# A change to a kernel

A Trainium2 kernel in raw Bass. Each change is traced through the code before it is run; then its result is given, and at the end why.

## The inputs

From the reference program:

~~~python
D_MODEL = 1024
BATCH = 1
SEQ = 512
DEPTH = 1
DEC_BATCH = 8
DEC_SEQ = 4
PAST_LEN = 1024
PAGE_SIZE = 128
S5_WIDTH = D_MODEL // 2
S5_GROUP = 16
S5_GROUPS = S5_WIDTH // S5_GROUP
S5_STATE = 64
N_HEADS = 8
HEAD_DIM = 64
ATT_WIDTH = N_HEADS * HEAD_DIM
IDX_HEADS = 8
IDX_DIM = 32
TOPK_MAX = 256
Q_BLOCK = 128
N_BUCKETS = 32
MAX_DISTANCE = 128
D_FF = 2816
EPS = 1e-6
IN_SPLITS = (S5_WIDTH, ATT_WIDTH, ATT_WIDTH, ATT_WIDTH, IDX_HEADS * IDX_DIM, IDX_DIM, IDX_HEADS, D_MODEL, D_MODEL)
D_IN = sum(IN_SPLITS)
kernel_name = 'hybrid_s5_dsa_macaron_step'
~~~

The reference program's inputs, by name, type and shape:

~~~text
x_prompt: float32 [1, 512, 1024]
x_sample: float32 [8, 4, 1024]
cache_k: float32 [1, 80, 128, 8, 64]
cache_v: float32 [1, 80, 128, 8, 64]
cache_kidx: float32 [1, 80, 128, 32]
state_s5_re: float32 [1, 8, 32, 64]
state_s5_im: float32 [1, 8, 32, 64]
page_table: int32 [8, 8]
g_ffn1: float32 [1, 1024]
w_ffn1_in: float32 [1, 1024, 5632]
w_ffn1_out: float32 [1, 2816, 1024]
g_mix: float32 [1, 1024]
w_in: float32 [1, 1024, 4392]
s5_lam_re: float32 [1, 32, 64]
s5_lam_im: float32 [1, 32, 64]
s5_log_dt: float32 [1, 32]
s5_b_re: float32 [1, 32, 64, 16]
s5_b_im: float32 [1, 32, 64, 16]
s5_c_re: float32 [1, 32, 16, 64]
s5_c_im: float32 [1, 32, 16, 64]
s5_d: float32 [1, 512]
w_s5_glu: float32 [1, 512, 2048]
w_att_proj: float32 [1, 512, 1024]
rel_bias: float32 [32, 8]
w_out: float32 [1, 1024, 1024]
g_ffn2: float32 [1, 1024]
w_ffn2_in: float32 [1, 1024, 5632]
w_ffn2_out: float32 [1, 2816, 1024]
g_final: float32 [1024]
~~~

## The kernel

This version passes the check below. Parts that the changes do not touch are left out, as marked.

~~~python
from contextlib import ExitStack
import math
import numpy as np
import concourse.bass as bass
from concourse import mybir
F32 = mybir.dt.float32
F32R = mybir.dt.float32r
BF16 = mybir.dt.bfloat16
I32 = mybir.dt.int32
ALU = mybir.AluOpType
ACT = mybir.ActivationFunctionType
AX = mybir.AxisListType
P = 128
D = 1024
DK = D // P
SEQ, NB, NS = 512, 8, 4
NT = SEQ + NB * NS
HALF = NT // 2
FF = 2816
FK = FF // P
HEADS, HD = 8, 64
IH, ID = 8, 32
TOPK_P, TOPK_S = SEQ // 4, 256
PAST, PAGE = 1024, 128
NPAGE = PAST // PAGE
NKEY = PAST + NB * NS
G, GC, ST = 32, 16, 64
GP = G // 2
CH = 8
NC = SEQ // CH
UC = NC + NB
NBKT = 32
EPS = 1e-6
MASK = -1e30
TAKEN = -3e38
C_U, C_Q, C_K, C_V, C_QI = 0, 512, 1024, 1536, 2048
NQI = IH * ID + ID + IH
C_GS, C_GA = C_QI + NQI, C_QI + NQI + D
# ... lines 39 to 67 left out
def build(nc, t, out):
    ctx = ExitStack()
    with ctx:
        def sb(name, shape, dt=F32):
            return ctx.enter_context(nc.sbuf_tensor(name, shape, dt))
# ... lines 73 to 76 left out
        hT = sb("hT", [P, DK, NT])
        biasmem = sb("biasmem", [P, HEADS * SEQ + NKEY])
# ... lines 79 to 81 left out
        kiT = sb("kiT", [P, NT])
        sg = sb("sg", [P, 2, NT])
        rstd = sb("rstd", [P, NT])
        ki4 = sb("ki4", [P, 5, 4, ID])
        qis = sb("qis", [P, NB, IH, NS])
        qbd = sb("qbd", [P, 4, NB, HEADS * NS])
        ident = sb("ident_sb", [P, P])
        caus = sb("caus", [P, P])
        ones = sb("ones", [P, P])
        gains = sb("gains", [P, 4, DK])
        epsc = sb("epsc", [P, 1])
        wtok = sb("wtok", [P, 4, IH])
        s0 = sb("s0", [P, 2, NB, GP])
# ... lines 95 to 97 left out
        pt_sb = sb("pt_sb", [1, NB * NPAGE], I32)
        ps = ctx.enter_context(nc.psum_tensor("ps", [P, 8, 512], F32))
# ... lines 100 to 109 left out
        hn = sb("hn", [P, DK, NT])
        wslot = sb("wslot", [P, 2, DK * NQI])
# ... lines 112 to 117 stand in the diff
        qT, kT = qkT[:, 0], qkT[:, 1]
# ... lines 119 to 122 left out
        gain_rows = idxm[0:4 * DK, 1984:1984 + P]
        yre = biasmem[:, 0:2304].rearrange("p (g k i) -> p g k i", g=GP, k=9)
        yim = biasmem[:, 2304:4608].rearrange("p (g k i) -> p g k i", g=GP, k=9)
# ... lines 126 to 133 left out
        uT = uv[:, 1, 0:4 * NT].rearrange("p (t n) -> p t n", t=4)
# ... lines 135 to 141 left out
        bbar = early[:, 1024:1536].rearrange("p (c g j) -> p c g j", c=2, g=GP)
        craw = early[:, 1536:2560].rearrange("p (c t n) -> p c t n", c=2, t=4)
        cT = early[:, 2560:3072].rearrange("p (c g i) -> p c g i", c=2, g=GP)
        s0raw = early[:, 3072:3328].rearrange("p (c n) -> p c n", c=2)
# ... lines 146 to 153 left out
        fin_t = ki4[:, :, :, :].rearrange("p a b c -> p (a b c)")[:, 0:512]
# ... lines 155 to 164 left out
        def v(k):
# ... lines 166 to 172 stand in the diff
        pexp = big[:, base + 1024:base + 2048].rearrange("p (b n) -> p b n", b=2)
        pT = big[:, base + 2048:base + 3072].rearrange("p (b n) -> p b n", b=2)
        ao = big[:, base + 3072:base + 4096].rearrange("p (b n) -> p b n", b=2)
# ... lines 176 to 189 stand in the diff
        ptS = big[:, base + 2112:base + 2112 + 9 * P].rearrange("p (k n) -> p k n", k=9)
# ... lines 191 to 202 left out
        rbexp = wflat[:, 4416:4544]
        tok_row_f = wslot[0:32, 0, 2048:2304].rearrange("p (g n) -> p g n", g=2)
        gaw = big[:, 8448:8448 + 2 * DK * P].rearrange("p (b k n) -> p b k n", b=2, k=DK)
        v_rows = vtok.rearrange("p a n -> p (a n)")
        ga_s = [qT[:, i, :] for i in range(4)] + [v_rows[:, NT * i:NT * i + NT] for i in range(3)] + [idxm[:, 1584:1584 + NT]]
        attw = wflat[:, 0:4 * D].rearrange("p (k n) -> p k n", k=4)
        fin_mix = biasmem[:, 0:2 * NT].rearrange("p (b n) -> p b n", b=2)
        out_part = biasmem[:, 2 * NT:4 * NT].rearrange("p (b n) -> p b n", b=2)
        running = (None, rstd, rstd, biasmem[:, 4 * NT:5 * NT])
        squares = kvtok[:, :, :, :].rearrange("p a b c -> p (a b c)")[:, 0:DK * NT].rearrange("p (k n) -> p k n", k=DK)
        ytok = xmem[:, 0:5 * D].rearrange("p (t d) -> p t d", t=5)
        scr_shift = nc.dram_tensor("scr_shift", [HEADS, 16, 640], F32, kind="Internal").ap()
        scr_u = nc.dram_tensor("scr_u", [CH, 4, P, NC], F32, kind="Internal").ap()
        scr_us = nc.dram_tensor("scr_us", [NS, 4, P, NB], F32, kind="Internal").ap()
        s = {n: sem(n) for n in (
            "gain_row_in", "oh_in", "caus_in", "gains_in", "par_in", "pt_in", "sample_const_in", "sample_onehot_in",
# ... lines 219 to 227 stand in the diff
            "pow_done", "prep_done", "input_mats_turned", "input_mats_out", "lag_kernels", "lag_kernels_out",
# ... lines 229 to 246 left out
        w_ready = [sem(f"w_ready{i}") for i in range(2)]
        kv_in = [[sem(f"kv_in{i}_{q}") for i in range(4)] for q in ("first", "last")]
        LAYERS = [("idx", 1, 1), ("u", 4, 1), ("q", 4, 1), ("kv", 4, 1), ("gs", 8, 1), ("glu", 8, 2)]
        first_tile, slot_base, n_, sl_ = {}, {}, 0, [0, 0]
        for name, cnt, d_ in LAYERS:
# ... lines 252 to 255 left out
        EV0 = 1
# ... lines 257 to 269 left out
        def in_parts(which, f0, m):
# ... lines 271 to 283 stand in the diff
                for i in range(cnt):
                    step(i // 2, i % 2, i)
# ... lines 286 to 300 left out
        MM0 = 1
        ALLT = n_
        ACT_PAGES = 6
# ... lines 304 to 335 stand in the diff
                    with sp.Fori(0, steps) as i:
                        for j in range(4):
                            sp.wait_ge(s["lo_done"], i * 4 + (u0 + j + FE0 - 3))
                            if kind == "in":
                                c0 = P * (f0 + j // 2) + FF * (j % 2)
# ... lines 341 to 350 left out
            sp.wait_ge(s["evac"], EV0 + first_tile["u"])
# ... lines 352 to 364 left out
# ... lines 365 to 370 stand in the diff
                sp.dma_start(out[n + "_sample"][0].rearrange("b s h d -> (b s) (h d)"), a[0:32, 4, :]).then_inc(s["kv_out"], 16)
            sp.wait_ge(s["fin_ev"], 1)
            for c, n in enumerate(("s5_re", "s5_im")):
# ... lines 374 to 382 stand in the diff
            sp.wait_ge(s["kv_used"], 4 + 32)
            sp.wait_ge(s["ga_mm"], 16)
            w_out = rows("w_out")
            with sp.Fori(0, 2) as i:
                for j in range(4):
                    sp.wait_ge(s["lo_done"], i * 4 + (FFN_UNITS + j + FE0 - 3))
                    sp.dma_start(wraw[:, j, :, :], w_out[:, :, bass.ds(i * (4 * P) + j * P, P)]).then_inc(raw_in[j], 16)
# ... lines 390 to 399 left out
        def _(pe):
            def acc(dst, pairs, **kw):
                for k, (a, b) in enumerate(pairs):
                    ins = pe.matmul(dst, a, b, start=(k == 0), stop=(k == len(pairs) - 1), **kw)
                return ins
            def slot_block(slot, k, m=P):
                return wslot[:, slot, k * P:k * P + m]
            def norm_sum(k, b=0):
                pe.wait_ge(s["sum_done"], (DK - 1) * k)
# ... lines 409 to 425 stand in the diff
# ... lines 426 to 432 left out
            def turn_x(k):
# ... lines 434 to 441 left out
                ins.then_inc(s["x_turned"], 1)
            def turn_outputs_matrix():
                pe.wait_ge(s["par_in"], 16 * 13)
# ... lines 445 to 452 stand in the diff
# ... lines 453 to 458 left out
                    def body(k):
                        if k == m - 1:
                            pe.wait_ge(s["act_ready"], count)
# ... lines 462 to 502 left out
            pe.sem_inc(s["mm_done"], MM0)
# ... lines 504 to 522 left out
            for k in range(2):
# ... lines 524 to 537 stand in the diff
                    pe.wait_ge(s["sqrt_done"], 1)
# ... lines 539 to 544 left out
            def idx_body(i, slot, n, ready):
# ... lines 546 to 557 left out
                acc(ps[0:8, b + 3, 256:288], [(w[:, k, 288:296], hn[:, k, SEQ:NT]) for k in range(DK)]).then_inc(s["mm_done"], 1)
            tiles(pe, "idx", idx_body)
            for r in range(4):
                if r >= 2:
# ... lines 562 to 571 stand in the diff
            def turn_tok(b, src):
                for tt in range(5):
                    m = P if tt < 4 else 32
# ... lines 575 to 599 stand in the diff
            for q in range(4):
                for g4 in range(4):
                    gp = 4 * q + g4
# ... lines 603 to 618 left out
            pe.wait_ge(s["evac"], EV0 + first_tile["gs"])
# ... lines 620 to 678 left out
                          start=True, stop=True, tile_position=(0, 32 * (b % 4))).then_inc(s["sample_logits"], 1)
            turn_pages(0)
            for both in range(NB // 2):
# ... lines 682 to 688 left out
                if both % 2:
                    g = both // 2
                    pe.wait_ge(s["sample_relu"], g + 1)
# ... lines 692 to 698 stand in the diff
                n = first_tile[layer] + i
                slot = n % 2
                if x % 2 == 0 and part == 0:
                    pe.wait_ge(w_ready[slot], slot_base[layer][slot] + (i // 2 + 1) * 16 * (1 if layer == "gs" else 2))
# ... lines 703 to 747 left out
            for x in range(34):
# ... lines 749 to 757 left out
# ... lines 758 to 768 stand in the diff
                n = 8 * g + i
                for half in range(2):
                    pe.wait_ge(kv_in[half][i % 4], 32 * (4 * g + i // 4 + 1))
                if i:
                    pe.wait_ge(s["k_out_act"], n)
# ... lines 774 to 780 stand in the diff
                b, q = 4 * g + i // 2, slice(32 * (i // 2), 32 * (i // 2) + 32)
# ... lines 782 to 798 left out
            for g in range(2):
# ... lines 800 to 818 left out
                pe.transpose(ps[0:32, 5, 0:P], pes[:, PAST:NKEY], ident[:]).then_inc(s["sample_probs_turned"], 1)
                pe.wait_ge(s["sample_probs_out"], g + 1)
                for i in range(8):
                    q = slice(32 * (i // 2), 32 * (i // 2) + 32)
# ... lines 823 to 829 stand in the diff
                        ins = pe.matmul(ps[q, 5, :], ptS[0:32, 8, q], vtok[0:32, 4, :], start=False, stop=True, skip_group_check=True)
# ... lines 831 to 835 left out
            for j in range(4):
                ins = acc(ps[:, 6, 32 * j:32 * j + 32], [(osel[:, g, P * j:P * j + P], row_tok[:, g, :]) for g in range(2)])
            ins.then_inc(s["sample_att_turned"], 1)
            pe.wait_ge(s["sample_att_out"], 1)
            pe.wait_ge(s["att_w_in"], 16)
            for i in range(DK):
                if i >= 2:
                    pe.wait_ge(s["att_ev"], i - 1)
                for h in range(2):
                    ins = acc(ps[:, 4 * (i % 2) + h, 0:HALF], [(attw[:, k, P * i:P * i + P], attT[:, k, h * HALF:(h + 1) * HALF]) for k in range(4)])
                ins.then_inc(s["att_mm"], 1)
            def mix_ready(k):
                pe.wait_ge(s["mix_ready"], k + 1)
# ... lines 849 to 866 left out
        def _(act_e):
# ... lines 868 to 879 left out
            def high(u, i, j):
                act_e.wait_ge(raw_in[j], i * 16 + 16 * (u // 4 + 1))
# ... lines 882 to 890 stand in the diff
# ... lines 891 to 896 left out
            def angles():
                act_e.wait_ge(s["ang_done"], 1)
                act_e.activation(v(7), v(2), ACT.Sin).then_inc(s["trig_done"], 1)
                act_e.activation(v(8), v(2), ACT.Sin, scale=0.5).then_inc(s["trig_done"], 1)
# ... lines 901 to 906 stand in the diff
                        ins = act_e.activation(cT[64 * h:64 * h + 64, c, :, :], src, ACT.Copy, scale=1.0 if c == 0 else -1.0)
                ins.then_inc(s["early_act"], 1)
# ... lines 909 to 973 left out
# ... lines 974 to 1000 stand in the diff
                act_e.wait_ge(s["mm_done"], MM0 + n + 1)
                o = uT[:, i, 0:SEQ].rearrange("p (t n) -> p n t", t=CH)
                c = HALF // CH
                act_e.activation(o[:, 0:c, :], ps[:, 4 * half, 0:HALF].rearrange("p (n t) -> p n t", t=CH), ACT.Copy)
# ... lines 1005 to 1019 stand in the diff
                    for k in range(CH):
# ... lines 1021 to 1027 stand in the diff
                    ins = act_e.activation(vst[:, c, 4 * q:4 * q + 4, 1:1 + UC], ps[:, 2 * q + c, 0:4 * UC].rearrange("p (g n) -> p g n", g=4), ACT.Copy)
# ... lines 1029 to 1051 left out
            def turned(j):
                act_e.wait_ge(s["y_turn"], j + 1)
                src = ps[:, 2 * j:2 * j + 2, 0:4 * UC].rearrange("p b (k n) -> p b k n", k=4)
                act_e.activation(yT[:, j, 0:SEQ].rearrange("p (b k n) -> p b k n", b=2, k=4), src[:, :, :, 0:NC], ACT.Copy)
                act_e.activation(yT[:, j, SEQ:NT].rearrange("p (k n) -> p k n", k=NS), src[:, 1, :, NC:UC], ACT.Copy).then_inc(s["y_turned"], 1)
            for q4 in range(4):
                outputs(q4)
# ... lines 1059 to 1075 stand in the diff
                row = bass.AP(tensor=scr_shift.tensor, offset=first, ap=[[639, 16], [16 * 640, HEADS], [1, SEQ]])
                act_e.dma_start(tb[16 * a:16 * a + 16, :, :], row).then_inc(s["bias_in"], 16)
            for g in range(2):
# ... lines 1079 to 1081 left out
                for k in range(4):
# ... lines 1083 to 1088 stand in the diff
                act_e.wait_ge(s["mm_done"], MM0 + n + 1)
                if layer == "gs":
                    act_e.activation(two(mixed[:, i, :]), pair(n % 2, 0), ACT.Sigmoid).then_inc(s["evac"], 1)
# ... lines 1092 to 1115 left out
            def ga_out(m):
                act_e.wait_ge(s["ga_mm"], m + 1)
                i, h = m // 2, m % 2
# ... lines 1119 to 1125 stand in the diff
                for i in range(8):
# ... lines 1127 to 1159 left out
            square(2, DK - 1)
# ... lines 1161 to 1168 stand in the diff
            pool.memset(epsc[:], EPS).then_inc(s["pool_const"], 1)
# ... lines 1170 to 1187 left out
            for k, n in enumerate(("g_ffn1", "g_mix", "g_ffn2", "g_final")):
                src = t[n] if n == "g_final" else t[n][0]
# ... lines 1190 to 1195 stand in the diff
# ... lines 1196 to 1224 left out
            def link(*ops):
                for ins in ops:
                    steps[0] += 1
                    ins.then_inc(s["pool_step"], 1)
                pool.wait_ge(s["pool_step"], steps[0])
# ... lines 1230 to 1253 left out
                 *[pool.tensor_copy(fin_p[:, c, :], vst[:, c, :, NC]) for c in range(2)])
# ... lines 1255 to 1260 stand in the diff
            for x in range(33):
# ... lines 1262 to 1269 left out
                if x > 16 and x % 2 == 0:
                    i = x // 2 - 1 - DK
                    n = first_tile["glu"] + i
                    pool.wait_ge(s["evac"], EV0 + n + 1)
# ... lines 1274 to 1280 stand in the diff
            count = [0]
            def link(*steps):
                for ins in steps:
                    count[0] += 1
                    ins.then_inc(s["dve_step"], 1)
                dve.wait_ge(s["dve_step"], count[0])
            def tt(o, a, b, op):
                return dve.tensor_tensor(o, a, b, op)
            def norm(k):
# ... lines 1290 to 1296 stand in the diff
            def scaled_low(j):
                dve.wait_ge(s["hnh_done"], j + 1)
# ... lines 1299 to 1315 left out
                dve.tensor_copy(hT[:, :, x_cols(k)], x_banks(2 + 4 * (k % 2), x_rows(k))).then_inc(s["x_out_dve"], 1)
# ... lines 1317 to 1376 left out
            dve.sem_inc(s["kv_used"], 4)
            dve.sem_inc(s["evac"], EV0)
# ... lines 1379 to 1435 left out
            def scaled_b():
# ... lines 1437 to 1442 left out
# ... lines 1443 to 1448 stand in the diff
            dve.wait_ge(s["mm_done"], MM0 + n + 1)
# ... lines 1450 to 1459 left out
            dve.tensor_scalar(wT8, ps[0:8, b + 3, 256:288], W_SCALE, None, ALU.mult).then_inc(s["evac"], 1)
            for r in range(4):
# ... lines 1462 to 1465 left out
# ... lines 1466 to 1473 stand in the diff
            def top(scores, rounds):
                n0 = topk_n[0]
                with dve.Fori(0, rounds) as i:
                    dve.max(out=top8[0:scores.shape[0], :], in_=scores).then_inc(s["topk_step"], 1)
                    dve.wait_ge(s["topk_step"], i * 2 + (n0 + 1))
                    dve.tensor_copy(topwait, top8[:, 0:1])
                    dve.match_replace(out=scores, in_to_replace=top8[0:scores.shape[0], :], in_values=scores, imm_value=TAKEN).then_inc(s["topk_step"], 1)
                    dve.wait_ge(s["topk_step"], i * 2 + (n0 + 2))
                topk_n[0] += 2 * rounds
            dve.wait_ge(s["caus_in"], 16)
            for x in range(24):
                qb, h = 1 + x // 8, x % 8
# ... lines 1486 to 1502 stand in the diff
                for h in range(2):
                    sl = slice(64 * h, 64 * h + 64)
# ... lines 1505 to 1528 left out
            for x in range(34):
# ... lines 1530 to 1542 left out
                if x >= 2 and (x - 2) % 8 == 7:
# ... lines 1544 to 1549 left out
                    tt(ao[:, qb % 2, :].rearrange("p (h d) -> p h d", h=HEADS), ps[:, 6, :].rearrange("p (h d) -> p h d", h=HEADS),
                       rinv[:, qb % 2, :].unsqueeze(2).broadcast_to([P, HEADS, HD]), ALU.mult).then_inc(s["att_scaled"], 1)
                    dve.wait_ge(s["att_turned"], qb + 1)
                    if qb == 0:
# ... lines 1554 to 1562 stand in the diff
                    n = 8 * g + i
                    dve.wait_ge(s["k_turned"], 4 * n + 4)
                    dve.sem_inc(s["kv_used"], 1)
# ... lines 1566 to 1634 left out
    for n, shape in OUTPUTS:
# ... lines 1636 to 1639 left out
~~~

## The check

Each version is built for the chip and then run in the instruction-level simulator with its race detector on. The run must end, and the outputs must be finite and agree with the reference within bounds. A version can fail by a data race, a semaphore race, a deadlock, NaN or inf, wrong values, a read of memory that it has not written, or a refusal by the build. The simulator fills memory that was never written with NaN and refuses most reads of bytes that still belong to an earlier tile.

## Change 1, to the kernel above

~~~diff
--- before.py
+++ after.py
@@ -112,6 +112,7 @@
         big = sb("big", [P, 10496])
         uv = sb("uv", [P, 2, G * (UC + 1)])
         idxm = sb("idxm", [P, 2160])
+        ohs = sb("ohs", [P, NKEY])
         tb = biasmem[:, 0:HEADS * SEQ].rearrange("p (h n) -> p h n", h=HEADS)
         bs = biasmem[:, HEADS * SEQ:]
         ktok, vtok = kvtok[:, 0], kvtok[:, 1]
@@ -166,7 +167,8 @@
             return s5v[:, k, :]
         mixed = big[:, 0:DK * NT].rearrange("p (m n) -> p m n", m=DK)
         base = DK * NT
-        sc = idxm[:, 0:512]
+        spare = qbd[:, :, :, :].rearrange("p j b r -> p (j b r)")
+        sc = [None, spare[:, 0:256], spare[:, 256:640], idxm[:, 0:512]]
         rl = idxm[:, 512:1536].rearrange("p (b n) -> p b n", b=2)
         selq = [None] + [idxm[:, 1584 + a // 2:1584 + (a + w) // 2].bitcast(BF16) for a, w in ((0, 256), (256, 384), (640, 512))]
         smx = big[:, base:base + 1024].rearrange("p (b n) -> p b n", b=2)
@@ -176,14 +178,14 @@
         attT = kvtok[:, 0, :, :].rearrange("p a b -> p (a b)")[:, 0:4 * NT].rearrange("p (j n) -> p j n", j=4)
         val = uv[:, 1, 0:2 * NT].rearrange("p (b n) -> p b n", b=2)
         wflat = wslot[:, :, :].rearrange("p s n -> p (s n)")
-        kring = [m.rearrange("p (r n) -> p r n", r=4) for m in (wflat[:, 0:2048], wflat[:, 2048:4096], biasmem[:, 0:2048], biasmem[:, 2048:4096])]
+        kpage = [[wflat[:, a:a + 512] for a in (1024, 1536, 3392, 3904)], [biasmem[:, 512 * k:512 * k + 512] for k in range(4)],
+                 [biasmem[:, 512 * k:512 * k + 512] for k in range(4, 8)], [wflat[:, a:a + 512] for a in (0, 512, 2368, 2880)]]
         kidx = big[:, 4096:6144].rearrange("p (n d) -> p n d", d=ID)
         kxT = wflat[:, 3392:4416].rearrange("p (b n) -> p b n", b=2)
         rls = big[:, 0:NKEY]
         scs = idxm[0:32, 0:NKEY]
         tbm = uv[:, 1, 2 * NT:2 * NT + 1024].rearrange("p (b n) -> p b n", b=2)
         sels = idxm[0:32, 1056:1056 + NKEY // 2].bitcast(BF16)
-        ohs = big[:, 8448:8448 + NKEY]
         pgT = uv[:, :, :].rearrange("p a n -> p (a n)")[:, 0:4096].rearrange("p (b j n) -> p b j n", b=2, j=4)
         sms = big[:, base:base + NKEY]
         pes = big[:, base + 1056:base + 1056 + NKEY]
@@ -219,9 +221,9 @@
             "kidx_in", "bias_in", "att_w_in", "shift_out", "toep_in", "u_out", "u_in", "kidx_out", "kv_out", "res_out",
             "mm_done", "evac",
             "unit_done", "hi_done", "lo_done", "ffn_ev", "silu_done", "acth_done", "act_ready",
-            "gain_row_out", "gains_turned", "gains_out", "x_turned", "x_out_act", "x_out_dve", "x_summed", "x_root",
+            "gain_row_out", "s0_out", "x_turned", "x_out_act", "x_out_dve", "x_summed", "x_root",
             "x_scaled", "xn_turned", "xn_high", "xn_low",
-            "sq_done", "sum_done", "ssum_done", "sqrt_done", "scaled", "norm_done", "hnh_done", "hnl_done",
+            "sq_done", "sum_done", "ssum_done", "sqrt_done", "norm_done", "hnh_done", "hnl_done",
             "gate_scaled", "out_scaled",
             "dve_step", "pool_step", "topk_step",
             "pool_const", "early_pe", "early_act", "shift_mm", "shift_ev", "dt_done", "ang_done", "trig_done",
@@ -271,13 +273,13 @@
             if which == 0:
                 return [(i, i + 1) for i in range(m // 2)]
             return [(0, 1), (1, m // 2)] if f0 == 0 else [(0, m // 2)]
-        def tiles(eng, name, body):
+        def tiles(eng, name, body, lo=0, hi=None):
             n0, (_, cnt, d) = first_tile[name], next(l for l in LAYERS if l[0] == name)
             def step(i2, j, i):
                 slot = (n0 + j) % 2
                 body(i, slot, i + n0, slot_base[name][slot] + (i2 + 1) * (16 * d))
             if cnt > 2:
-                with eng.Fori(0, cnt // 2) as r:
+                with eng.Fori(lo, hi or cnt // 2) as r:
                     for j in range(2):
                         step(r, j, r * 2 + j)
             else:
@@ -304,32 +306,44 @@
         def kidx_page(eng, i):
             pg = eng.value_load(pt_sb[0:1, bass.ds(i, 1)], min_val=0, max_val=t["cache_kidx"].shape[1] - 1)
             eng.dma_start(one(kidx, i), t["cache_kidx"][0][bass.ds(pg, 1), :, :].rearrange("a p d -> p (a d)")).then_inc(s["kidx_in"], 16)
+        def page_load(eng, first, src, g, c, i, r):
+            eng.wait_ge(s["kv_used"], i * 4 + (16 * g + 8 * c + r + 1))
+            for k in range(first, first + 2):
+                pg = eng.value_load(pt_sb[0:1, bass.ds(i * 16 + (32 * g + 4 * r + k), 1)], min_val=0, max_val=src.shape[0] - 1)
+                eng.dma_start(kpage[r][k], src[bass.ds(pg, 1), :, :].rearrange("a p d -> p (a d)")).then_inc(kv_in[first // 2][r], 16)
         def page_loads(eng, first):
             for g in range(2):
                 for c, n in enumerate(("cache_k", "cache_v")):
                     src = t[n][0].rearrange("n p h d -> n p (h d)")
-                    with eng.Fori(0, 2) as i:
+                    if g == 0 and c == 0:
+                        eng.wait_ge(s["scores_biased"], 32)
+                        for r in (1, 2):
+                            page_load(eng, first, src, g, c, 0, r)
+                        eng.wait_ge(s["mm_done"], MM0 + ALLT)
+                        page_load(eng, first, src, g, c, 0, 3)
                         for r in range(4):
-                            eng.wait_ge(s["kv_used"], i * 4 + (16 * g + 8 * c + r + 1))
-                            if r == 2:
-                                eng.wait_ge(s["scores_biased"], 32)
-                            for k in range(first, first + 2):
-                                pg = eng.value_load(pt_sb[0:1, bass.ds(i * 16 + (32 * g + 4 * r + k), 1)], min_val=0, max_val=src.shape[0] - 1)
-                                eng.dma_start(kring[r][:, k, :], src[bass.ds(pg, 1), :, :].rearrange("a p d -> p (a d)")).then_inc(kv_in[first // 2][r], 16)
+                            page_load(eng, first, src, g, c, 1, r)
+                    else:
+                        with eng.Fori(0, 2) as i:
+                            for r in range(4):
+                                page_load(eng, first, src, g, c, i, r)
+        def first_pages(eng, first):
+            eng.wait_ge(s["sample_logits"], NB)
+            page_load(eng, first, t["cache_k"][0].rearrange("n p h d -> n p (h d)"), 0, 0, 0, 0)
         @block.sync
         def _(sp):
             sp.dma_start(ident[:], t["ident"]).then_inc(ident_in, 16)
             for k in range(4):
                 sp.dma_start(xtok[:, k, :], t["x_prompt"][0, P * k:P * k + P, :]).then_inc(x_in[k], 16)
             sp.dma_start(xtok[0:32, 4, :], t["x_sample"].rearrange("b s d -> (b s) d")).then_inc(x_in[4], 16)
-            def load(layer, *parts):
+            def load(layer, *parts, lo=0, hi=None):
                 def body(i, slot, n, ready):
                     sp.wait_ge(s["mm_done"], n + (MM0 - 1))
                     for at, w, c0, width in parts:
                         kb = w.shape[1]
                         dst = wslot[:, slot, at * P:at * P + kb * width].rearrange("p (k n) -> p k n", k=kb)
                         sp.dma_start(dst, w[:, :, bass.ds(i * width + c0, width)]).then_inc(w_ready[slot], 16)
-                tiles(sp, layer, body)
+                tiles(sp, layer, body, lo, hi)
             def load_ffn(which, w_in, w_out):
                 for kind, f0, m, u0, t0, a0 in ffn_plan(which):
                     steps = m // 2 if kind == "in" else 2
@@ -365,6 +379,7 @@
             with sp.Fori(0, (NB * NPAGE - 4 * ACT_PAGES) // 4) as i:
                 for k in range(4):
                     kidx_page(sp, i * 4 + k)
+            load("gs", (0, rows("w_in"), C_GS, P), hi=1)
             sp.wait_ge(s["evac"], EV0 + first_tile["gs"])
             for a, n in ((ktok, "k"), (vtok, "v")):
                 sp.dma_start(out[n + "_prompt"][0, 0].rearrange("(t p) h d -> p t (h d)", p=P), a[:, 0:4, :]).then_inc(s["kv_out"], 16)
@@ -374,9 +389,9 @@
                 sp.dma_start(out[n + "_sample"][0].rearrange("b (g s) p -> (b g) (s p)", s=2), fin_t[:, P * c:P * c + P]).then_inc(s["res_out"], 16)
                 sp.dma_start(out[n + "_prompt"][0, 0].rearrange("(g s) p -> g (s p)", s=2),
                              fin_t[0:GP, 256 + P * c:384 + P * c]).then_inc(s["res_out"], 16)
-            load("gs", (0, rows("w_in"), C_GS, P))
+            load("gs", (0, rows("w_in"), C_GS, P), lo=1)
             load("glu", (0, rows("w_s5_glu"), 0, P), (4, rows("w_s5_glu"), D, P))
-            sp.wait_ge(s["mm_done"], MM0 + ALLT)
+            first_pages(sp, 0)
             page_loads(sp, 0)
             sp.wait_ge(s["kv_used"], 4 + 30)
             sp.dma_start(attw, rows("w_att_proj")).then_inc(s["att_w_in"], 16)
@@ -409,17 +424,6 @@
                 for h in range(2):
                     ins = pe.matmul(ps[:, b + h, 0:HALF], ones[:], running[k][:, h * HALF:(h + 1) * HALF], start=True, stop=True)
                 ins.then_inc(s["ssum_done"], 1)
-            def linear(layer, outs):
-                def body(i, slot, n, ready):
-                    half = slot
-                    pe.wait_ge(w_ready[slot], ready)
-                    pe.wait_ge(s["evac"], n + (EV0 - 1))
-                    for o, (k0, kb, x) in enumerate(outs):
-                        for h in range(2):
-                            ins = acc(ps[:, half * 4 + 2 * o + h, 0:HALF],
-                                      [(slot_block(slot, k0 + k), x[:, k, h * HALF:(h + 1) * HALF]) for k in range(kb)])
-                    ins.then_inc(s["mm_done"], 1)
-                tiles(pe, layer, body)
             def unit(w_at, x_hi, x_lo, kb, bank, block_wait=None, lo_at=lambda k: k):
                 for k in range(kb):
                     if block_wait is not None:
@@ -445,8 +449,10 @@
                 pe.wait_ge(s["x_out_dve"], 2)
                 for c in range(2):
                     for k in range(4):
-                        ins = pe.transpose(ps[:, 6 + c, P * k:P * k + P], craw[:, c, k, :], ident[:])
-                ins.then_inc(s["early_pe"], 1)
+                        pe.transpose(ps[:, 6 + c, P * k:P * k + P], craw[:, c, k, :], ident[:])
+                pe.wait_ge(s["gains_in"], 16 * 4)
+                pe.wait_ge(s["x_out_act"], 3)
+                pe.transpose(ps[:, 2, 0:4 * DK], gain_rows, ident[0:4 * DK, 0:4 * DK]).then_inc(s["early_pe"], 1)
             def ffn(which):
                 def norm_block(k):
                     if which == 0:
@@ -524,14 +530,13 @@
                 ins = pe.matmul(ps[0:HEADS, 6 + k, 0:320], relb, ohp[0:NBKT, 320 * k:320 * k + 320], start=True, stop=True)
             ins.then_inc(s["shift_mm"], 1)
             for c in range(2):
-                pe.transpose(ps[:, 5, P * c:P * c + P], s0raw[:, c, :], ident[:])
-            pe.wait_ge(s["gains_in"], 16 * 4)
-            pe.transpose(ps[:, 5, 256:256 + 4 * DK], gain_rows, ident[0:4 * DK, 0:4 * DK]).then_inc(s["gains_turned"], 1)
+                ins = pe.transpose(ps[:, 5, P * c:P * c + P], s0raw[:, c, :], ident[:])
+            ins.then_inc(s["shift_mm"], 1)
             pe.wait_ge(s["prep_done"], 1)
             for r in range(8):
                 c, g4 = r // 4, r % 4
                 if r == 3:
-                    pe.wait_ge(s["gains_out"], 1)
+                    pe.wait_ge(s["s0_out"], 1)
                 if r == 4:
                     pe.wait_ge(s["shift_ev"], 1)
                 if r == 6:
@@ -562,10 +567,11 @@
                     pe.wait_ge(s["lag_kernels_out"], r - 1)
                 for q in range(4):
                     gp = 4 * r + q
-                    for h in range(2):
-                        sl = slice(64 * h, 64 * h + 64)
-                        ins = acc(ps[0:16, 4 + 2 * (r % 2) + h, P * q:P * q + P],
-                                  [(bbar[sl, 0, gp, :], yre[sl, gp, 0:CH, :]), (bbar[sl, 1, gp, :], yim[sl, gp, 0:CH, :])])
+                    for c, y in enumerate((yre, yim)):
+                        for h in range(2):
+                            sl = slice(64 * h, 64 * h + 64)
+                            ins = pe.matmul(ps[0:16, 4 + 2 * (r % 2) + h, P * q:P * q + P], bbar[sl, c, gp, :], y[sl, gp, 0:CH, :],
+                                            start=(c == 0), stop=(c == 1), skip_group_check=True)
                 ins.then_inc(s["lag_kernels"], 1)
             pe.wait_ge(s["lag_kernels_out"], 4)
             pe.wait_ge(s["evac"], EV0 + first_tile["u"])
@@ -575,25 +581,37 @@
                     dst = ps[:, b, P * tt:P * tt + P] if tt < 4 else ps[:, b + 1, 0:32]
                     ins = pe.transpose(dst, src(tt, m), ident[0:m, 0:m])
                 return ins
-            turn_tok(4, lambda tt, m: ki4[0:m, tt, :, :].rearrange("p r d -> p (r d)")).then_inc(s["index_keys_turned"], 1)
+            turn_tok(2, lambda tt, m: ki4[0:m, tt, :, :].rearrange("p r d -> p (r d)")).then_inc(s["index_keys_turned"], 1)
             for h in range(IH):
                 ins = pe.transpose(ps[:, 6, 32 * h:32 * h + 32], qis4[:, h, :, :].rearrange("p r d -> p (r d)"), ident[0:32, 0:32])
             ins.then_inc(s["index_keys_turned"], 1)
-            pe.wait_ge(s["index_keys_out"], 2)
-            def logits(qb):
+            def logits(qb, half):
                 w = P * (qb + 1)
-                for h in range(IH):
+                for h in range(4 * half, 4 * half + 4):
                     x = 8 * (qb - 1) + h
                     r = slice(32 * (h % 4), 32 * (h % 4) + 32)
                     if x >= 4:
                         pe.wait_ge(s["relu_done"], x - 3)
                     pe.matmul(ps[:, LOGIT_BANK[h % 4], 0:w], qiT[r, h // 4, P * qb:P * qb + P], kiT[r, 0:w],
                               start=True, stop=True).then_inc(s["logits_ready"], 1)
-            logits(1)
-            linear("u", [(0, DK, hn)])
-            logits(2)
-            linear("q", [(0, DK, hn)])
-            logits(3)
+            def linear_tile(layer, i):
+                n = first_tile[layer] + i
+                slot = n % 2
+                pe.wait_ge(w_ready[slot], slot_base[layer][slot] + 16 * (i // 2 + 1))
+                if n >= 2:
+                    pe.wait_ge(s["evac"], n + (EV0 - 1))
+                for h in range(2):
+                    ins = acc(ps[:, 4 * slot + h, 0:HALF], [(slot_block(slot, k), hn[:, k, h * HALF:(h + 1) * HALF]) for k in range(DK)])
+                ins.then_inc(s["mm_done"], 1)
+            for i in range(4):
+                linear_tile("u", i)
+                if i == 0:
+                    pe.wait_ge(s["index_keys_out"], 2)
+                logits(1 + i // 2, i % 2)
+            for i in range(4):
+                linear_tile("q", i)
+                if i < 2:
+                    logits(3, i)
             pe.wait_ge(s["relu_done"], 24)
             pe.wait_ge(s["evac"], EV0 + first_tile["kv"])
             pe.wait_ge(s["u_in"], 16 * (CH + NS))
@@ -692,7 +710,12 @@
                     for k, (c0, c1) in enumerate(cols):
                         ins = pe.matmul(ps[0:32, 5 + k, 0:c1 - c0], wsel[:, g, :], rls[:, c0:c1], start=(g == 0), stop=(g == 1))
                     ins.then_inc(s["sample_index"], 1)
+            pe.wait_ge(s["sample_onehot_in"], 16)
+            for b, (c0, c1) in enumerate(cols):
+                ins = pe.matmul(ps[:, b, 0:c1 - c0], rbexp, ohs[:, c0:c1], start=True, stop=True)
+            ins.then_inc(s["sample_bias"], 1)
             pe.wait_ge(s["sample_index_out"], 1)
+            pe.wait_ge(s["sample_bias_out"], 1)
             def tile_half(x, part):
                 i = x // 2 % DK
                 layer = "gs" if x < 16 else "glu"
@@ -758,11 +781,6 @@
                 if x >= 2 and (x - 2) % 8 == 7:
                     p_turn_out((x - 2) // 8)
             pe.wait_ge(s["evac"], EV0 + ALLT)
-            pe.wait_ge(s["sample_onehot_in"], 16)
-            for b, (c0, c1) in enumerate(cols):
-                ins = pe.matmul(ps[:, b, 0:c1 - c0], rbexp, ohs[:, c0:c1], start=True, stop=True)
-            ins.then_inc(s["sample_bias"], 1)
-            pe.wait_ge(s["sample_bias_out"], 1)
             pe.wait_ge(s["att_out"], 4)
             pe.wait_ge(s["sample_selected"], 1)
             def k_turn(g, i):
@@ -774,7 +792,7 @@
                     pe.wait_ge(s["k_out_dve"], n)
                 for j in range(4):
                     for k in range(4):
-                        ins = pe.transpose(ps[:, 3 + j, P * k:P * k + P], kring[i % 4][:, k, P * j:P * j + P], ident[:])
+                        ins = pe.transpose(ps[:, 3 + j, P * k:P * k + P], kpage[i % 4][k][:, P * j:P * j + P], ident[:])
                     ins.then_inc(s["k_turned"], 1)
             def k_score(g, i):
                 n = 8 * g + i
@@ -823,7 +841,7 @@
                     for half in range(2):
                         pe.wait_ge(kv_in[half][i % 4], 32 * (4 * g + 2 + i // 4 + 1))
                     for k in range(4):
-                        ins = pe.matmul(ps[q, 5, :], ptS[:, 4 * (i % 2) + k, q], kring[i % 4][:, k, :], start=(i % 2 == 0 and k == 0),
+                        ins = pe.matmul(ps[q, 5, :], ptS[:, 4 * (i % 2) + k, q], kpage[i % 4][k], start=(i % 2 == 0 and k == 0),
                                         stop=False, skip_group_check=True)
                     ins.then_inc(s["kv_used"], 1)
                     if i % 2:
@@ -882,9 +900,6 @@
                 if not (isinstance(i, int) and u + 4 * i < 2):
                     act_e.wait_ge(s["unit_done"], i * 4 + (u - 1))
                 act_e.activation(wh[:, j % 2, :, :], wraw[:, j, :, :], ACT.Copy).then_inc(s["hi_done"], 1)
-            def gain(k, j):
-                act_e.wait_ge(s["scaled"], DK * (k // 2) + j + 1)
-                act_e.activation(hn[:, j, :], hn[:, j, :], ACT.Copy, scale=gains[:, k, j:j + 1]).then_inc(s["norm_done"], 1)
             def scaled_high(j):
                 act_e.wait_ge(*h_ready(2, j))
                 act_e.activation(hnh[:, j, :], hT[:, j, :], ACT.Copy, scale=gains[:, 2, j:j + 1]).then_inc(s["hnh_done"], 1)
@@ -901,6 +916,7 @@
                 act_e.activation(v(4), v(1), ACT.Exp).then_inc(s["trig_done"], 1)
             def output_matrix():
                 act_e.wait_ge(s["early_pe"], 1)
+                act_e.activation(gains[:].rearrange("p k j -> p (k j)"), ps[:, 2, 0:4 * DK], ACT.Copy)
                 for c in range(2):
                     for h in range(2):
                         src = ps[64 * h:64 * h + 64, 6 + c, :].rearrange("p (g s i) -> p g s i", s=2, i=GC)[:, :, h, :]
@@ -974,27 +990,22 @@
             first_units(0)
             ffn(0, {1: step_size, 3: angles})
             root(1)
-            act_e.wait_ge(s["gains_turned"], 1)
-            act_e.activation(gains[:].rearrange("p k j -> p (k j)"), ps[:, 5, 256:256 + 4 * DK], ACT.Copy)
-            act_e.activation(s0[:].rearrange("p c b g -> p (c b g)"), ps[:, 5, 0:256], ACT.Copy).then_inc(s["gains_out"], 1)
-            act_e.wait_ge(s["shift_mm"], 1)
+            act_e.wait_ge(s["shift_mm"], 2)
+            act_e.activation(s0[:].rearrange("p c b g -> p (c b g)"), ps[:, 5, 0:256], ACT.Copy).then_inc(s["s0_out"], 1)
             act_e.activation(shrow.rearrange("p (b n) -> p b n", b=2), ps[0:HEADS, 6:8, 0:320], ACT.Copy).then_inc(s["shift_ev"], 1)
             act_e.wait_ge(s["shift_ev"], 1)
             act_e.dma_start(scr_shift, shrow.unsqueeze(1).broadcast_to([HEADS, 16, 640])).then_inc(s["shift_out"], 16)
-            act_e.wait_ge(s["gains_out"], 1)
             for r in range(8):
                 act_e.wait_ge(s["input_mats_turned"], r + 1)
                 act_e.activation(gb[:, r // 4, 4 * (r % 4):4 * (r % 4) + 4, :].rearrange("p g n -> p (g n)"), ps[:, (r + 2) % 8, :], ACT.Copy).then_inc(s["input_mats_out"], 1)
-                gain(1, r)
-            def relus(qb):
+            def relus(qb, half):
                 w = P * (qb + 1)
-                for h in range(IH):
+                for h in range(4 * half, 4 * half + 4):
                     x = 8 * (qb - 1) + h
                     act_e.wait_ge(s["logits_ready"], x + 1)
                     if x >= 2:
                         act_e.wait_ge(s["index_added"], x - 1)
                     act_e.activation(rl[:, x % 2, 0:w], ps[:, LOGIT_BANK[h % 4], 0:w], ACT.Relu).then_inc(s["relu_done"], 1)
-            relus(1)
             for i in range(4):
                 n = first_tile["u"] + i
                 half = n % 2
@@ -1005,15 +1016,16 @@
                 act_e.activation(o[:, c:NC, :], ps[:, 4 * half + 1, 0:SEQ - HALF].rearrange("p (n t) -> p n t", t=CH), ACT.Copy)
                 act_e.activation(uT[:, i, SEQ:NT].rearrange("p (t n) -> p n t", t=NS),
                                  ps[:, 4 * half + 1, SEQ - HALF:HALF].rearrange("p (n t) -> p n t", t=NS), ACT.Copy).then_inc(s["evac"], 1)
-            act_e.wait_ge(s["evac"], EV0 + first_tile["u"] + 4)
-            for k in range(4):
-                act_e.dma_start(scr_u[:, k].rearrange("t p n -> p t n"), uT[:, k, 0:SEQ].rearrange("p (t n) -> p t n", t=CH)).then_inc(s["u_out"], 16)
-                act_e.dma_start(scr_us[:, k].rearrange("t p n -> p t n"), uT[:, k, SEQ:NT].rearrange("p (t n) -> p t n", t=NS)).then_inc(s["u_out"], 16)
-            relus(2)
+                act_e.wait_ge(s["evac"], EV0 + n + 1)
+                act_e.dma_start(scr_u[:, i].rearrange("t p n -> p t n"), uT[:, i, 0:SEQ].rearrange("p (t n) -> p t n", t=CH)).then_inc(s["u_out"], 16)
+                act_e.dma_start(scr_us[:, i].rearrange("t p n -> p t n"), uT[:, i, SEQ:NT].rearrange("p (t n) -> p t n", t=NS)).then_inc(s["u_out"], 16)
+                relus(1 + i // 2, i % 2)
             for i in range(4):
                 n = first_tile["q"] + i
                 act_e.wait_ge(s["mm_done"], MM0 + n + 1)
                 act_e.activation(two(qT[:, i, :]), pair(n % 2, 0), ACT.Copy, scale=HD ** -0.5).then_inc(s["evac"], 1)
+                if i < 2:
+                    relus(3, i)
                 if i == 1:
                     act_e.wait_ge(s["u_out"], 16 * 8)
                     act_e.wait_ge(s["u_zero"], 1)
@@ -1021,7 +1033,6 @@
                         act_e.dma_start(uch[16 * k:16 * k + 16, :, 0:NC], scr_u[k].rearrange("q (g c) n -> c (q g) n", c=GC)).then_inc(s["u_in"], 16)
                     for k in range(NS):
                         act_e.dma_start(uch[64 + 16 * k:80 + 16 * k, :, NC:UC], scr_us[k].rearrange("q (g c) n -> c (q g) n", c=GC)).then_inc(s["u_in"], 16)
-            relus(3)
             for q in range(4):
                 act_e.wait_ge(s["chunk_inputs"], q + 1)
                 for c in range(2):
@@ -1059,17 +1070,15 @@
                 if q4:
                     turned(q4 - 1)
             turned(3)
+            act_e.wait_ge(s["fin_mm"], 1)
+            act_e.wait_ge(s["kidx_out"], 32)
+            act_e.activation(fin_t[:, 0:256], ps[:, 0, 0:256], ACT.Copy)
+            act_e.activation(fin_t[0:GP, 256:512], ps[0:GP, 0, 256:512], ACT.Copy).then_inc(s["fin_ev"], 1)
             act_e.wait_ge(s["y_turned"], 4)
             act_e.activation(gT[:, :, 0:SEQ].rearrange("p k (n t) -> p k n t", t=CH),
                              yT[:, :, 0:SEQ].rearrange("p k (t n) -> p k n t", t=CH), ACT.Gelu_apprx_tanh).then_inc(s["gelu_done"], 1)
             act_e.activation(gT[:, :, SEQ:NT].rearrange("p k (n t) -> p k n t", t=NS),
                              yT[:, :, SEQ:NT].rearrange("p k (t n) -> p k n t", t=NS), ACT.Gelu_apprx_tanh).then_inc(s["gelu_done"], 1)
-            act_e.wait_ge(s["fin_mm"], 1)
-            act_e.wait_ge(s["kidx_out"], 32)
-            act_e.activation(fin_t[:, 0:256], ps[:, 0, 0:256], ACT.Copy)
-            act_e.activation(fin_t[0:GP, 256:512], ps[0:GP, 0, 256:512], ACT.Copy).then_inc(s["fin_ev"], 1)
-            act_e.wait_ge(s["gelu_done"], 2)
-            act_e.dma_start(ohs, t["oh_sample"]).then_inc(s["sample_onehot_in"], 16)
             act_e.wait_ge(s["shift_out"], 16)
             for a in range(8):
                 first = P - 1 - 16 * a
@@ -1083,6 +1092,9 @@
                     act_e.activation(rls[:, 0:PAST].rearrange("p (j r n) -> p r j n", j=2, r=4)[:, k],
                                      ps[:, k, 0:256].rearrange("p (j n) -> p j n", j=2), ACT.Relu)
                 act_e.activation(rls[:, PAST:NKEY], ps[:, 0, 256:288], ACT.Relu).then_inc(s["sample_relu"], 1)
+            act_e.wait_ge(s["sample_bias"], 1)
+            act_e.activation(bs[:, PAST:NKEY], ps[:, 2, 0:32], ACT.Copy)
+            act_e.activation(bs[:, 0:PAST].rearrange("p (b n) -> p b n", b=2), ps[:, 0:2, :], ACT.Copy).then_inc(s["sample_bias_out"], 1)
             def tile_out(tl):
                 i, layer = tl % DK, ("gs", "glu")[tl // DK]
                 n = first_tile[layer] + i
@@ -1119,7 +1131,6 @@
                 act_e.activation(ga_s[i][:, h * HALF:(h + 1) * HALF], ps[:, 7, 0:HALF], ACT.Sigmoid).then_inc(s["ga_ev"], 1)
                 if h and i + 2 < DK:
                     ga_load(i + 2)
-            act_e.wait_ge(s["sample_bias"], 1)
             ga_load(0)
             ga_load(1)
             for g in range(2):
@@ -1161,8 +1172,6 @@
             high(FFN_UNITS + 1 + DK, 0, (DK + 1) % 4)
             ffn(1)
             root(3)
-            for j in range(DK):
-                gain(3, j)
         @block.gpsimd
         def _(pool):
             pool.memset(ones[:], 1.0)
@@ -1190,6 +1199,7 @@
                 pool.dma_start(gain_rows[DK * k:DK * k + DK, :], src.rearrange("(k p) -> k p", p=P)).then_inc(s["gains_in"], 16)
             pool.dma_start(caus[:], t["causal"]).then_inc(s["caus_in"], 16)
             pool.dma_start(pt_sb[:], t["page_table"].rearrange("b (o n) -> o (b n)", o=1)).then_inc(s["pt_in"], 16)
+            pool.dma_start(ohs[:], t["oh_sample"]).then_inc(s["sample_onehot_in"], 16)
             pool.sem_inc(s["pool_gated"], 2)
             pool.wait_ge(s["pow_done"], 1)
             pool.wait_ge(s["early_act"], 1)
@@ -1255,6 +1265,7 @@
             advance([fin_s[:, c] for c in range(2)], [s0[:, c] for c in range(2)],
                     [apow[:, 4, c, :].unsqueeze(1).broadcast_to([P, NB, GP]) for c in range(2)], (NB, GP))
             pool.sem_inc(s["scan_done"], 1)
+            first_pages(pool, 2)
             pool.wait_ge(s["bias_in"], 16 * HEADS)
             pool.wait_ge(s["caus_in"], 16)
             pool.wait_ge(s["gelu_done"], 2)
@@ -1274,7 +1285,6 @@
                     pool.tensor_tensor(mixed[:, i, :], mixed[:, i, :], sg[:, n % 2, :], ALU.mult).then_inc(s["val_gated"], 1)
                     pool.wait_ge(s["val_gated"], i + 1)
                     pool.tensor_tensor(mixed[:, i, :], mixed[:, i, :], val[:, n % 2, :], ALU.mult).then_inc(s["pool_gated"], 1)
-            pool.wait_ge(s["mm_done"], MM0 + ALLT)
             page_loads(pool, 2)
         @block.vector
         def _(dve):
@@ -1290,7 +1300,8 @@
                 dve.wait_ge(s["sqrt_done"], k)
                 link(dve.reciprocal(rstd[:], rstd[:]))
                 for j in range(DK):
-                    tt(hn[:, j, :], hT[:, j, :], rstd[:], ALU.mult).then_inc(s["scaled"], 1)
+                    dve.scalar_tensor_tensor(out=hn[:, j, :], in0=hT[:, j, :], scalar=gains[:, k, j:j + 1], in1=rstd[:],
+                                             op0=ALU.mult, op1=ALU.mult).then_inc(s["norm_done"], 1)
             def root_inverse(k):
                 dve.wait_ge(s["sqrt_done"], k)
                 link(dve.reciprocal(rstd[:], rstd[:]))
@@ -1443,6 +1454,7 @@
                 link(tt(dd, dd, ident[0:GC, 0:GC].unsqueeze(1).broadcast_to([GC, G, GC]), ALU.mult))
             ffn(0, {2: angles, 5: first_power, 6: lambda: powers(apow, 1, 2), 7: lambda: powers(apow, 4), 8: scaled_b,
                     9: chunk_powers, 10: lambda: powers(cpow, 2), 11: lambda: powers(cpow, 4)})
+            dve.wait_ge(s["early_act"], 1)
             norm(1)
             n = first_tile["idx"]
             b = 4 * (n % 2)
@@ -1466,8 +1478,8 @@
                 link(ins)
                 dve.tensor_tensor(kbuf[r][:, :, 0:GC], kbuf[r][:, :, 0:GC], dd[:, 8 * r:8 * r + 8, :], ALU.add).then_inc(s["lag_kernels_out"], 1)
             dve.wait_ge(s["index_keys_turned"], 1)
-            dve.tensor_copy(kiT[:, 0:SEQ], ps[:, 4, :])
-            dve.tensor_copy(kiT[:, SEQ:NT], ps[:, 5, 0:32]).then_inc(s["index_keys_out"], 1)
+            dve.tensor_copy(kiT[:, 0:SEQ], ps[:, 2, :])
+            dve.tensor_copy(kiT[:, SEQ:NT], ps[:, 3, 0:32]).then_inc(s["index_keys_out"], 1)
             dve.wait_ge(s["index_keys_turned"], 2)
             dve.tensor_copy(qis[:].rearrange("p b h q -> p h b q"), ps[:, 6, 0:256].rearrange("p (h b q) -> p h b q", h=IH, b=NB)).then_inc(s["index_keys_out"], 1)
             topk_n = [0]
@@ -1486,17 +1498,18 @@
                 w = P * (qb + 1)
                 dve.wait_ge(s["relu_done"], x + 1)
                 if h == 0:
-                    dve.tensor_scalar(sc[:, 0:w], rl[:, x % 2, 0:w], wtok[:, qb, 0:1], None, ALU.mult).then_inc(s["index_added"], 1)
+                    dve.tensor_scalar(sc[qb], rl[:, x % 2, 0:w], wtok[:, qb, 0:1], None, ALU.mult).then_inc(s["index_added"], 1)
                 else:
                     dve.wait_ge(s["index_added"], x)
-                    dve.scalar_tensor_tensor(out=sc[:, 0:w], in0=rl[:, x % 2, 0:w], scalar=wtok[:, qb, h:h + 1], in1=sc[:, 0:w],
+                    dve.scalar_tensor_tensor(out=sc[qb], in0=rl[:, x % 2, 0:w], scalar=wtok[:, qb, h:h + 1], in1=sc[qb],
                                              op0=ALU.mult, op1=ALU.add).then_inc(s["index_added"], 1)
-                if h == 7:
-                    dve.wait_ge(s["index_added"], x + 1)
-                    link(tt(sc[:, w - P:w], sc[:, w - P:w], caus[:], ALU.add))
-                    top(sc[:, 0:w], TOPK_P // 8)
-                    dve.tensor_scalar(selq[qb], sc[:, 0:w], 0.5 * TAKEN, MASK, ALU.is_ge, ALU.mult).then_inc(s["prompt_selected"], 1)
-                    dve.wait_ge(s["prompt_selected"], qb)
+            dve.wait_ge(s["index_added"], 24)
+            for qb in range(1, 4):
+                w = P * (qb + 1)
+                link(tt(sc[qb][:, w - P:w], sc[qb][:, w - P:w], caus[:], ALU.add))
+                top(sc[qb], TOPK_P // 8)
+                dve.tensor_scalar(selq[qb], sc[qb], 0.5 * TAKEN, MASK, ALU.is_ge, ALU.mult).then_inc(s["prompt_selected"], 1)
+                dve.wait_ge(s["prompt_selected"], qb)
             dve.wait_ge(s["evac"], EV0 + first_tile["kv"])
             link(dve.memset(qbd[:].rearrange("p j b r -> p (j b r)"), 0.0))
             for j in range(4):
@@ -1554,9 +1567,6 @@
                         dve.wait_ge(s["kv_out"], 16 * 4)
                     dve.tensor_copy(attT[:, :, P * qb:P * qb + P], ps[:, 7, :].rearrange("p (j n) -> p j n", j=4)).then_inc(s["att_out"], 1)
             dve.tensor_scalar(sels, scs, 0.5 * TAKEN, MASK, ALU.is_ge, ALU.mult).then_inc(s["sample_selected"], 1)
-            dve.wait_ge(s["sample_bias"], 1)
-            dve.tensor_copy(bs[:, 0:PAST].rearrange("p (b n) -> p b n", b=2), ps[:, 0:2, :])
-            dve.tensor_copy(bs[:, PAST:NKEY], ps[:, 2, 0:32]).then_inc(s["sample_bias_out"], 1)
             dve.wait_ge(s["pool_gated"], 2 + 8)
             for g in range(2):
                 for i in range(8):
~~~

### Trace

1. Hunks in order.
   - Buffers: `ohs` gets its own `[P, NKEY]` tensor. `sc` becomes three views, two of them in `qbd`. `kring` becomes `kpage`, whose sets 0 and 3 lie in `wflat` and sets 1 and 2 in `biasmem`.
   - Semaphores: `gains_turned`, `gains_out` and `scaled` go; `s0_out` comes.
   - `tiles` and `load` take `lo`/`hi`. `page_load` and `first_pages` are new. The first two `gs` tiles load earlier.
   - PE: the gain transpose moves to bank 2; the lag loop is reordered; key transposes move to banks 2 and 3; u/q tiles interleave with logits; the sample bias matmul moves before the gs tiles.
   - ACT: `gain` is removed, `gains` is evacuated early, u stores are issued per tile, `fin_t` moves before Gelu, and ACT evacuates `bs`.
   - Pool: loads `ohs` early and calls `first_pages`. DVE: the norm is fused, and selection runs after all 24 index additions.

2. Can `sc` in `qbd` clash? The views take 256 and 384 of 4*8*32 = 1024 columns. `dve.wait_ge(s["index_added"], 24)` precedes selection, and each `top` round waits for its own replacement. The `qbd` memset comes later on DVE, after `prompt_selected` has been waited for. Among the printed users this closes.

3. Are the gains ready for `norm(1)`? PE waits for `gains_in` 64 and `x_out_act` 3, then transposes `[32,128]` into `ps[:, 2, 0:32]`. ACT copies that before the operations ending in `early_act`, and DVE now waits `early_act` 1. The fused `scalar_tensor_tensor` gives hT * gain * rstd, with the reciprocal passed through `link`. Later PE writes to bank 2 inside the first FFN are left out.

4. Does the lag reorder break accumulation? For one q the order is c0/h0, c0/h1, c1/h0, c1/h1. The banks are 4+2*(r%2)+h, so the two open groups sit in different banks. The Trainium skill's PSUM page says a first matmul clears the bits of its own bank and quadrants only, so c1 still adds. Columns of an earlier q keep their data. This is sound.

5. `shift_mm` now reaches 2. ACT waits for 2, then reads banks 5, 6 and 7. PE waits `s0_out` before r=3, which is bank 5, and `shift_ev` before r=4, which is bank 6. Both rewrites are covered.

6. u/q interleave: the tile order is idx 0, u 1..4, q 5..8, kv 9..12, gs 13..20, glu 21..28.
   - Tile 1 uses banks 4 and 5, after `lag_kernels_out` 4. Tile 2 uses banks 0 and 1 with `evac` >= 2.
   - Keys in banks 2 and 3 follow the idx evacuation, `evac` >= EV0+1.
   - PE runs u0, logits(1,0), u1, logits(1,1), and so on to q1, logits(3,1), q2, q3. ACT's evacuations and relus follow the same sequence, so no circular wait appears.
   - Each u store waits `evac` >= EV0+n+1 after its own activation. Eight stores still make `u_out` 128.

7. Early `gs` load: `hi=1` covers tiles 13 and 14, waiting for `mm_done` 13 and 14, so tiles 11 and 12 have left slots 1 and 0. `lo=1` then runs r=1..3. Each tile is 1024 columns, at 0..1024 or 2368..3392. Other `wflat` views are left out.

8. Sample bias: PE waits `sample_onehot_in` and has already waited `sample_relu` 2, so banks 0..2 are free. ACT writes `bs`, and PE waits `sample_bias_out` before the tiles. Later DVE readers of `bs` depend on PE scores issued after that wait. `rbexp` at 4416:4544 is outside the gs and glu slots; its writer is left out.

9. `first_pages`: set 0 is `wflat` 1024..2048 and 3392..4416. `kxT` at 3392..4416 is finished at `sample_logits` 8, which is waited for. Glu parts are 4*128 = 512 columns each, ending at 1024 in a slot, so they do not touch set 0. Sets 1 and 2 wait `scores_biased` 32 for `tb`. Set 3, at `wflat` 0..1024 and 2368..3392, waits `mm_done` 1+29 = 30. The first-fill gates hold.

10. Page counting: load number m = 16g+8c+4i+r waits `kv_used` >= m+1. The count starts at 4 and gains one per consumed load, so it is 4+m+1 after load m is consumed. The first loads pass at 1..4; load 16 (g=1, c=0, i=0, r=0) needs 17, so load 12 is consumed; load 31 needs 32, so load 27, the previous holder of set 3, is consumed. The ring itself is safe.

11. What releases `wflat` to the next owner? The unchanged lines are `sp.wait_ge(s["kv_used"], 4 + 30)` and `sp.dma_start(attw, rows("w_att_proj"))`, with `attw = wflat[:, 0:4 * D]`, columns 0..4096. Value 34 means loads 0..29 are consumed. Loads 30 and 31 are g=1, c=1, i=1, r=2 and r=3.
    - Before, sets 2 and 3 were both in `biasmem`, so 30 was exactly enough.
    - Now load 30 uses set 2 in `biasmem`, but load 31 uses set 3: `wflat[:, a:a + 512] for a in (0, 512, 2368, 2880)`, all inside `attw`.

12. Does another line close that? Load 31 is read by PE at i=7 of the second V pass, `pe.matmul(ps[q, 5, :], ptS[...], kpage[i % 4][k], ...)`, whose increment takes `kv_used` to 36. SP may issue `attw` as soon as i=5 has made it 34, with the matmuls of i=6 and i=7 still to come. SP's last earlier gate is 32, for load 31 itself. PE's `att_w_in` wait protects the new weights' reader, not the old page's reader.

13. There is a second overlap: SP's pages 0 and 1 of load 31, and Pool's pages 2 and 3, are DMAs into the same columns whose `kv_in` increments SP never awaits. The DMA page says DMAs sharing a queue or engine are not ordered in their writes, and that the ordering available is the completion semaphore. So `attw` against those page writes is unordered too. The following `4 + 32` wait stands after the `attw` DMA and guards `w_out` only.

14. Remaining places: `gaw` no longer shares bytes with `ohs`, so dropping ACT's `sample_bias` wait there is harmless. `fin_t` keeps its `fin_mm` and `kidx_out` waits; PE's exact place for `fin_mm` is left out. Pool waiting for `sample_logits` shows no printed dependence back on later Pool work.

15. Ranking: the fault on the printed lines is the `attw` load into ring set 3, released two consumptions too early. It is unordered with the last V matmuls and the last page writes on every schedule. Wrong values may follow from it, but the race detector should meet the conflicting accesses first. The forecast is a data race.

Verdict before the run: it fails with a data race (chance of passing: 4 in 100).

### Result

The version failed with a data race.

~~~text
RaceCondition: Single-core race (core 0)
WRITE(wslot) without proper synchronization with prior op WRITE(wslot) that updates kv_in3_first to 240, but this WRITE only waited on kv_in3_first >= 224. Both are SDMA packets (numbered per (queue, engine) ring, over the whole run, in the order their producers registered them): prior is packets on HWDGE queue of SP (qSPDynamicHW) engines 0,1,2,3,4,5,6,7,8,9,10,11,12,13,14,15 (#235 on engine 0); current is packets on HWDGE queue of SP (qSPDynamicHW) engines 0,1,2,3,4,5,6,7,8,9,10,11,12,13,14,15 (#237 on engine 0): same ring (engine 0), but no packet from #235 up to (not including) #237 carrie [cut]
Prior Instruction I-1386 :  SP DMACopy out=[dt.float32@wslot_set:[[4736, 128], [1, 512]], R64[SP_bcreg0_lo:SP_bcreg0_hi]] in=[dt.float32@in_cache_v_set:R[SP_tmp_1384][[512, 128], [1, 512]], R64[SP_bcreg0_lo:SP_bcreg0_hi]] queue=qSPDynamicHW mode=Copy oob_is_err=True cce_op=AluOpType.bypass single_packet=False ant_dge_precooked=True  update:S[kv_in3_first]+=16
Current Instruction I-1410 :  SP DMACopy wait:S[kv_used]>=34 out=[dt.float32@wslot_set:[[4736, 128], [1024, 4], [1, 1024]]] in=[dt.float32@in_w_att_proj_set:[[1024, 128], [131072, 4], [1, 1024]]] queue=qSPDynamicHW mode=Copy oob_is_err=True cce_op=AluOpType.bypass single_packet=False ant_dge_precooked=True  update:S[att_w_in]+=16
~~~

## Trying a fix

Steps 11 to 13 found this. The prior write is SP's first page of load 31, set 3's eighth: `kv_in3_first` goes from 7 * 32 = 224 to 240. The current write is `attw`, gated at `kv_used` 34; load 31 needs 36.

~~~diff
--- before.py
+++ after.py
@@ -394,5 +394,5 @@
             first_pages(sp, 0)
             page_loads(sp, 0)
-            sp.wait_ge(s["kv_used"], 4 + 30)
+            sp.wait_ge(s["kv_used"], 4 + 32)
             sp.dma_start(attw, rows("w_att_proj")).then_inc(s["att_w_in"], 16)
             sp.wait_ge(s["kv_used"], 4 + 32)
~~~

Value 36 comes from the last V matmuls, after PE has waited for both halves of load 31 at 256. It therefore orders `attw` after all page writes and reads. None of those loads or matmuls needs `att_w_in`, so no circular wait arises. The remaining risk is a second fault in left-out lines, hidden until now because the run stopped at `attw`; most of the change had already run by then. Chance of passing: 87 in 100.

The patched version passed the check.

The run confirms that waiting for 36 removes the race and that no wait becomes circular; the patched version was not run on a chip. It cures the fault, giving up the overlap of the `attw` load with the V matmuls of `i` = 6 and 7. The code shows a narrower place: `attw` columns 1024 to 2047 lie in set 0 alone and could keep the early wait in a DMA of their own, which no run tried.

## Why change 1 failed

The rule that decides the case is on the Trainium skill's DMA page: two DMAs on one queue have no write order, and the ordering available to the kernel is the completion semaphore. Before the change, ring sets 2 and 3, and with them loads 30 and 31, lay in `biasmem`; that alone protected the early `attw` load.

A chip could give wrong values (inferred, not run): the weights can overwrite load 31's pages before the V matmul reads them.

The trace in hindsight. The forecast was right. Steps 11 and 13 decided it. Step 13's page-write overlap is the pair the message names; step 12's overlap with the last V matmuls comes from the same early wait, and the message does not name it. In the patched version both are ordered: PE brings `kv_used` to 36 only after its waits for both halves of load 31 and after the matmuls that read it.

Steps 3, 7, 8, 9 and 14 leaned on left-out lines: bank 2 in the first FFN, other `wflat` views, the writer of `rbexp`, the place of `fin_mm`. The pass of the patched version, which keeps those lines, settles them for the check only.

To carry over. When ring slots move to other memory, recount each later wait that hands that memory to a new owner: list which load last uses each slot, and compare the wait's value with the last load whose bytes the new owner covers.
